# A change to a kernel

A Trainium2 kernel in raw Bass. Each change is traced through the code before it is run; then its result is given, and at the end why.

## The inputs

From the reference program:

~~~python
D_MODEL = 1024
BATCH = 1
SEQ = 256
DEPTH = 2
N_A_LAYERS = DEPTH // 2
N_B_LAYERS = DEPTH - N_A_LAYERS
LRU_WIDTH = D_MODEL
LRU_HEADS = 8
LRU_BLOCK = LRU_WIDTH // LRU_HEADS
CONV_WIDTH = 4
LRU_C = 8.0
ATTN_HEADS = 16
ATTN_HEAD_DIM = 64
ATTN_WIDTH = ATTN_HEADS * ATTN_HEAD_DIM
Q_BLOCK = 128
PEER_HEADS = 8
PEER_NKEYS = 128
PEER_EXPERTS = PEER_NKEYS * PEER_NKEYS
PEER_TOPK = 16
PEER_QDIM = 256
PEER_HALF = PEER_QDIM // 2
PEER_CHUNK = 128
PLE_DIM = 256
EPS = 1e-6
DEPTH_2 = 1
D_ATTN = D_MODEL // 2
HEAD_DIM_A = 64
N_HEADS_A = D_ATTN // HEAD_DIM_A
DILATED_PAIRS = ((128, 1), (512, 4), (2048, 16))
D_REC = D_MODEL - D_ATTN
HGRN_EXPAND = 128
N_HEADS_R = D_REC // HGRN_EXPAND
HEAD_DIM_R = D_REC // N_HEADS_R
HGRN_CHUNK = 32
D_FORGET = N_HEADS_R * HGRN_EXPAND
D_IN = 3 * D_ATTN + 2 * D_FORGET + 2 * D_REC
N_EXPERTS = 32
TOP_K = 4
D_FF = D_MODEL
SWIGLU_LIMIT = 7.0
SWIGLU_ALPHA = 1.702
MOE_BLOCK = 128
_drawn_inputs = setup_inputs
def setup_inputs(seed=0):
    out = dict(first_inputs(seed))
    for name, value in second_inputs(seed + 1).items():
        if name != "x":
            out[name + "_2"] = value
    return out
def setup_inputs(seed=0):
    import zlib
    import numpy as np
    out = dict(_drawn_inputs(seed))
    spreads = {}
    factors = {'a_b_r': 5.425,
     'a_b_i': 5.209,
     'norm_ffn': 2.799,
     'norm_ple': 4.641,
     'hgrn_lb_2': 3.028,
     'hgrn_norm_w_2': 2.674,
     'g_post_ffn_2': 3.97,
     'b_router_2': 2.669,
     'b_gu_2': 8.0,
     'b_down_2': 8.0}
    for name, (base, spread) in spreads.items():
        noise = np.random.default_rng([zlib.crc32(name.encode()), seed]).standard_normal(out[name].shape)
        drawn = base * np.exp(spread * noise) if base else spread * noise
        out[name] = __import__('jax').numpy.asarray(drawn.astype(out[name].dtype))
    for name, factor in factors.items():
        out[name] = (out[name] * factor).astype(out[name].dtype)
    return out
~~~

## The kernel

This version passes the check below. Parts that the changes do not touch are left out, as marked.

~~~python
from contextlib import ExitStack
import numpy as np
import concourse.bass as bass
from concourse import mybir
F32 = mybir.dt.float32
F32R = mybir.dt.float32r
U32 = mybir.dt.uint32
I32 = mybir.dt.int32
ALU = mybir.AluOpType
ACT = mybir.ActivationFunctionType
AX = mybir.AxisListType
P = 128
T = 256
TT = T // P
D = 1024
KC = D // P
# ... lines 17 to 20 left out
TOPK = 16
# ... lines 22 to 29 left out
PAIRS = PH * TT
X_BANK, OUT_BANK = (4, 2), (6, 0)
PICKS = PAIRS * TOPK
BATCH = 4
DIAGS = 8
# ... lines 35 to 49 stand in the diff
def stream_plan():
    first, ends, engine, nth = {}, [], [], []
    count = {"A": 0, "D": 0}
# ... lines 53 to 61 left out
VECS = ("norm_mix0", "norm_mix1", "kv_norm", "norm_ffn0", "norm_ffn1", "norm_ple0", "norm_ple1", "final_norm",
        "conv0", "conv1", "conv2", "conv3", "conv_b", "b_r", "b_i", "lam",
        "g_pre_mix", "g_post_mix", "g_pre_ffn", "g_post_ffn", "mix_norm", "c", "lb",
        "ada0", "ada1", "ada2", "ada3", "ada4", "ada5")
V = {n: i for i, n in enumerate(VECS)}
# ... lines 67 to 91 left out
def build(nc, d):
    FIRST, ENDS, TILE_ENGINE, TILE_NTH = stream_plan()
    def tile0(stage):
        s = FIRST[stage]
        return ENDS[s - 1] if s else 0
    with ExitStack() as ctx:
        def sb(name, shape, dt=F32):
            return ctx.enter_context(nc.sbuf_tensor(name, shape, dt))
        def sem(name):
            return ctx.enter_context(nc.semaphore(name))
        ring = sb("ring", [P, RING, SLOT])
        big = sb("big", [P, 32768])
        def region(at, *shape):
            n = int(np.prod(shape))
            v = big[:, at:at + n]
            if len(shape) == 2:
                return v.rearrange("p (a b) -> p a b", a=shape[0])
            if len(shape) == 3:
                return v.rearrange("p (a b c) -> p a b c", a=shape[0], b=shape[1])
            return v
        h = sb("h", [P, TT, D])
        xT = region(20480, KC, T)
# ... lines 114 to 128 left out
        gated = sb("gated", [P, PICKS])
# ... lines 130 to 140 left out
        psum = ctx.enter_context(nc.psum_tensor("psum", [P, 8, 512], F32))
        def V8(name):
            return vecs[:, V[name], :]
# ... lines 144 to 148 left out
        scores = region(112 * T, TT, 16, NK)
        qT = region(96 * T, 16, T)
# ... lines 151 to 157 stand in the diff
        pT = region(26624, 2, T)
        gate0 = region(27136, D)
        first = region(28672, 1, D)
        xT2 = region(2048, KC, T)
        kT = region(4096, KC, T)
        qbT = region(6144, KC, T)
# ... lines 164 to 167 left out
        lm = [region(at, 4, 384) for at in (22528, 24064, 0, 10240)]
        za = region(26624, 8, 384)
        zs = region(29696, 8, 384)
        row_f = region(29696, D)
        row_m, row_g = uv_more[:, 0:D], uv_more[:, D:2 * D]
# ... lines 173 to 178 stand in the diff
        gm, gf, rm, rf = (tiny[:, i, :] for i in (9, 10, 11, 12))
        qaT = region(4096, 4, T)
# ... lines 181 to 231 left out
        S = region(14144, TT, CAP)
# ... lines 233 to 249 left out
        loaded = [sem(f"half_loaded{i}") for i in range(2 * RING)]
        uv_loaded = [sem(f"uv_loaded{r}") for r in range(ROWS)]
        keys_loaded = sem("keys_loaded")
        x_back, rows_ready, gexp_in, gexp_out = sem("x_back"), sem("rows_ready"), sem("gexp_in"), sem("gexp_out")
        dots_ready, gelu_ready, gated_act = sem("dots_ready"), sem("gelu_ready"), sem("gated_act")
        gdiag_ready, v_done = sem("gdiag_ready"), sem("v_done")
        tile_done = sem("tile_done")
        act_took = sem("act_took")
        dve_took = sem("dve_took")
        x_loaded = sem("x_loaded")
        small_loaded = sem("small_loaded")
        var_ready, std_ready, hs_ready = sem("var_ready"), sem("std_ready"), sem("hs_ready")
        turned, xT_ready = sem("turned"), sem("xT_ready")
        pads_ready, conv_ready, spl_ready = sem("pads_ready"), sem("conv_ready"), sem("spl_ready")
        expl_ready = sem("expl_ready")
        tanh_ready, sqrt_ready, gated_ready = sem("tanh_ready"), sem("sqrt_ready"), sem("gated_ready")
        p_loaded, late_loaded = sem("p_loaded"), sem("late_loaded")
        z_done, zabs_ready, zs_ready, zlog_ready, lm_ready = sem("z_done"), sem("zabs_ready"), sem("zs_ready"), sem("zlog_ready"), sem("lm_ready")
        suffix_done, aexp_in, aexp_out, a_ready = sem("suffix_done"), sem("aexp_in"), sem("aexp_out"), sem("a_ready")
        o_done, o_taken = sem("o_done"), sem("o_taken")
# ... lines 270 to 276 stand in the diff
            "lb_in", "lb_sig", "f", "logf", "b", "exp", "kd")]
        kdt_done, kdt_taken, am_done, am_taken, delta_done, state_ready, ro_done = [sem(f"rec_{n}") for n in (
            "kdt_done", "kdt_taken", "am_done", "am_taken", "delta_done", "state", "out")]
        moe_loaded, logits_done, gexp2_in, gexp2_out, g_ready, gT_done, gT_ready, bd_done, act_ready, sig_ready = [
            sem(f"moe_{n}") for n in ("loaded", "logits", "exp_in", "exp_out", "gates", "gates_turned", "gatesT",
                                      "bias_out", "act", "sigmoid")]
        w_loaded = [sem(f"moe_w{i}") for i in range(HALVES)]
        w_free, w_here, cell_ready, cell_seen, cell_taken, first_ready = [sem(f"moe_{n}") for n in (
            "w_free", "w_here", "expert_ready", "expert_seen", "expert_taken", "first_onehot")]
        lasts_ready, sel4_done, xg_taken, xg_turned = [sem(f"moe_{n}") for n in (
            "last_blocks", "selection_spread", "rows_taken", "rows_turned")]
        nb_ready, start_done, sel_ready, table_done = [sem(f"moe_{n}") for n in (
            "nblocks", "starts", "selection", "table")]
        gate_up_done, gate_taken, gather_done, x_taken, S_ready, SG_ready, E_ready = [sem(f"moe_{n}") for n in (
            "gate_up", "gate_taken", "gather_done", "x_taken", "onehot", "gates_onehot", "bias_onehot")]
        turn_done, actT_taken, sgt_done, sgt_taken, out_taken, moe_done = [sem(f"moe_{n}") for n in (
            "act_turned", "act_taken", "sg_turned", "sg_taken", "out_taken", "done")]
# ... lines 294 to 299 stand in the diff
        last_gains = sem("last_gains")
        block = ctx.enter_context(nc.Block())
        @block.sync
        def _(sp):
            for t in range(TT):
                sp.dma_start(h[:, t, :], d["x"][0, t * P:(t + 1) * P, :]).then_inc(x_loaded, 16)
            def half(n, f, src, words=SLOT):
                at = f * words // 2
                sp.dma_start(ring[:, n % RING, at:at + words // 2], src[:, at:at + words // 2]).then_inc(
                    loaded[2 * (n % RING) + f], 16)
            def load(n, src, words=SLOT):
                b = n - RING
                for f in range(2):
                    if b >= 0 and f == 0:
                        sp.wait_ge(tile_done, ENDS[b])
                    half(n, f, src, words)
            def plain(stage, w):
                for s in range(w.shape[0]):
                    load(FIRST[stage] + s, w[s])
            def peer(l):
                plain(f"peer_q{l}", d["peer_wq"][l])
                plain(f"ple_gate{l}", d["ple_gate"][l])
# ... lines 322 to 331 stand in the diff
                load(FIRST["qkv"] + s, w)
            sp.wait_ge(tile_done, ENDS[FIRST["peer_q0"] + 3])
            sp.dma_start(keys[:], d["keys"][1]).then_inc(keys_loaded, 16)
            plain("bo", d["bo"])
# ... lines 336 to 342 stand in the diff
            sp.wait_ge(da_o, DIL_HEADS)
            for r in range(KC):
                sp.dma_start(wring[r], w[0, r]).then_inc(w_loaded[r], 16)
            for s in range(2):
                sp.wait_ge(tile_done, ENDS[FIRST["mix_out"] + s])
                for r in range(KC + 2 * s, KC + 2 * s + 2):
                    sp.dma_start(wring[r], w[0, r]).then_inc(w_loaded[r], 16)
            sp.wait_ge(lasts_ready, 1)
            for e in range(1, E2):
                last = sp.value_load(lasts[0:1, e:e + 1], min_val=0, max_val=BLOCKS - 2)
                for r in range(HALVES):
                    sp.wait_ge(w_free, last * HALVES + (r + 1))
                    sp.dma_start(wring[r], w[e, r]).then_inc(w_loaded[r], 16)
            for t in range(TT):
                sp.wait_ge(y_ready, t + 1)
                sp.dma_start(d["out"][0, t * P:(t + 1) * P, :], hs[:, t, :]).then_inc(out_stored, 16)
            sp.wait_ge(out_stored, 16 * TT)
        @block.tensor
        def _(pe):
# ... lines 362 to 365 left out
            def bank_free(m):
                if m >= 3:
                    pe.wait_ge(act_took if TILE_ENGINE[m - 3] == "A" else dve_took, TILE_NTH[m - 3])
            def features(stage, s, rhs, free=bank_free, extra=0, n=None, between=None):
                n = FIRST[stage] + s if n is None else n
                w = slot_in(n, extra).rearrange("p (k f) -> p k f", k=KC)
                m = ENDS[n - 1] if n else 0
                for t in range(2):
                    free(m + t)
                    for f in range(2):
                        c = (2 * t + f) * P
                        for k in range(KC):
                            mm = pe.matmul(psum[:, (m + t) % 3, f * T:(f + 1) * T], w[:, k, c:c + P], rhs[:, k, :],
                                           start=(k == 0), stop=(k == KC - 1))
                        if f:
                            mm.then_inc(tile_done, 1)
                        if between:
                            between(2 * t + f)
            def tokens(stage, s, lhs, free=bank_free, extra=0, n=None, between=None):
# ... lines 385 to 387 left out
                for t in range(TT):
                    free(m + t)
                    for k in range(KC):
                        mm = pe.matmul(psum[:, (m + t) % 3, :], lhs[:, k, t * P:(t + 1) * P], w[:, k, :],
                                       start=(k == 0), stop=(k == KC - 1))
                        if k == KC - 1:
# ... lines 394 to 405 left out
            def spread(n, vec, half, bank=3):
                if n >= 4:
                    pe.wait_ge(row_taken, n - 1)
                for k in range(4):
                    mm = pe.matmul(psum[:, bank, k * P:(k + 1) * P],
# ... lines 411 to 422 stand in the diff
                    if k % 4 == 0:
                        w = slot_in(n, halves=(k // 4,)).rearrange("p (k f) -> p k f", k=KC)
                    g = slice(32 * (k % 4), 32 * (k % 4) + 32)
# ... lines 426 to 433 stand in the diff
                mm.then_inc(mod_turned, 1)
# ... lines 435 to 459 stand in the diff
            def peer(l, i):
                turn(i)
                pe.wait_ge(xT_ready, 4 * (i + 1) + 4 * l)
                def turn_back(t):
                    for k in range(KC):
                        mm = pe.transpose(psum[:, X_BANK[t] + k // 4, (k % 4) * P:(k % 4 + 1) * P],
                                          xT[:, k, t * P:(t + 1) * P], ident)
                    mm.then_inc(x_back, 1)
                def mix_rows(n):
                    t, at = n // (PICKS // TT), n % (PICKS // TT)
                    pe.wait_ge(gdiag_ready, PICKS * l + n + 1)
                    for c in range(2):
                        mm = pe.matmul(psum[:, OUT_BANK[t] + c, :], gdiag[:, n % DIAGS, :],
                                       uv[(PICKS * l + n) % ROWS][:, D + c * 512:D + (c + 1) * 512],
                                       start=(at == 0), stop=(at == PICKS // TT - 1), skip_group_check=True)
                    mm.then_inc(v_done, 1)
                for s in range(4):
                    features(f"peer_q{l}", s, xT)
                    m = ENDS[FIRST[f"peer_q{l}"] + s] - 2
                    pe.wait_ge(keys_loaded, 16 * (l + 1))
                    pe.wait_ge(act_took, TILE_NTH[m - 1])
# ... lines 481 to 492 left out
                pe.wait_ge(act_took, TILE_NTH[ENDS[FIRST[f"peer_q{l}"] + 3] - 1])
# ... lines 494 to 506 left out
                for n in range(BATCH, PICKS):
# ... lines 508 to 516 left out
                    if n == 180 and l:
                        pe.wait_ge(gate0_ready, 4)
                        for half in range(2):
                            spread(half, V8("final_norm"), half, 6 + half)
# ... lines 521 to 524 left out
            def ple(l, i):
# ... lines 526 to 529 left out
                for s in range(2):
                    n = FIRST[f"ple_gate{l}"] + s
                    w = slot_in(n).rearrange("p (k f) -> p k f", k=KC)
                    m = ENDS[n] - 1
                    bank_free(m)
# ... lines 535 to 545 stand in the diff
                    pe.wait_ge(aexp_in, 8)
                elif g:
                    pe.wait_ge(zs_ready, g)
                pe.wait_ge(act_took, TILE_NTH[tile0("qkv") + (3 if g < 2 else 7)])
                for a in range(4 * g, 4 * g + 4):
                    r = slice(64 * (a % 2), 64 * (a % 2) + 64)
# ... lines 552 to 556 left out
            def suffix(g):
                pe.wait_ge(lm_ready, 2 if g < 2 else 4)
                for a in range(4 * g, 4 * g + 4):
# ... lines 560 to 562 left out
                    pe.matmul(z[:, 128:256], ones, lm[g][:, a % 4, 256:384], start=True, stop=False, skip_group_check=True)
                    pe.matmul(z, tri, lm[g][:, a % 4, :], start=False, stop=True, skip_group_check=True).then_inc(
# ... lines 565 to 575 left out
            tokens("qkv", 4, xT, between=lambda j: attention(8 + j))
            tokens("qkv", 5, xT, between=lambda j: attention(12 + j))
            pe.wait_ge(act_took, TILE_NTH[tile0("bo") - 1])
            for c in range(HEADS // 2):
# ... lines 580 to 584 left out
                for s in range(2):
                    a = 2 * c + s
                    o = psum[64 * s:64 * s + 64, 4 + c % 4, 0:256]
                    pe.matmul(o[:, 128:256], v_sb[:, 1, a * 64:a * 64 + 64], w_sb[:, a, 256:384],
                              start=True, stop=False, skip_group_check=True)
                    mm = pe.matmul(o, v_sb[:, 0, a * 64:a * 64 + 64], w_sb[:, a, 0:256],
                                   start=False, stop=True, skip_group_check=True)
# ... lines 592 to 595 left out
            peer(1, 4)
            ple(1, 5)
# ... lines 598 to 603 stand in the diff
                if a:
                    pe.wait_ge(kdt_taken, a)
# ... lines 606 to 614 left out
            def chunk(c):
                if c:
                    pe.wait_ge(state_ready, 4 * c)
                else:
                    pe.wait_ge(act_took, TILE_NTH[tile0("mix_in") + 5])
                    pe.wait_ge(kdt_taken, REC_HEADS)
                    pe.wait_ge(am_taken, 2 * REC_HEADS)
                for a in range(REC_HEADS):
                    r = slice(CHUNK * (c % 4), CHUNK * (c % 4) + CHUNK)
# ... lines 624 to 626 left out
            def rec_out(t):
                pe.wait_ge(state_ready, 16 * t + 12)
                for a in range(REC_HEADS):
                    o = psum[:, 6 + t, a * P:(a + 1) * P]
                    pe.matmul(o, am[:, a, t, :], vr[:, t, a * P:(a + 1) * P], start=True, stop=False,
                              skip_group_check=True)
# ... lines 633 to 648 left out
            tokens("mix_in", 2, xT)
            features("mix_in", 3, xT, between=decayed_keys)
            features("mix_in", 4, xT, between=recurrence)
            tokens("mix_in", 5, xT, between=lambda j: recurrence(4 + j))
            tokens("mix_in", 6, xT, between=lambda j: recurrence(8 + j))
            pe.wait_ge(ro_taken, 2)
            pe.wait_ge(act_took, TILE_NTH[tile0("mix_in") + 11])
            def dil_scores(a):
                if a >= 2:
                    pe.wait_ge(da_in, a - 1)
                r = slice(64 * (a % 2), 64 * (a % 2) + 64)
# ... lines 660 to 665 left out
            for a in range(DIL_HEADS):
                if a + 2 < DIL_HEADS:
                    dil_scores(a + 2)
                pe.wait_ge(da_p, a + 1)
# ... lines 670 to 678 stand in the diff
                c = slice(a * 64, a * 64 + 64)
                pe.matmul(psum[:, 7, 0:64], pmT[:, a % 2, 0:128], va[:, 0, c], start=True, stop=True)
# ... lines 681 to 687 stand in the diff
            pe.wait_ge(xT_ready, 36)
            def rows(n):
                for k in n:
                    spread(2 + k, (rm, gf, shift_f, rf)[k // 2], k % 2, 3 + 4 * (k % 2))
            tokens("mix_out", 0, xT, between=lambda j: rows(((0, 1), (2,), (3,), (4,))[j]))
            tokens("mix_out", 1, xT, between=lambda j: rows(((5, 6), (7,), (), ())[j]))
            pe.wait_ge(row_taken, 10)
            turn(8, ysb)
            def gather():
                for t in range(TT):
                    for c in range(2):
                        mm = pe.matmul(psum[CAP * c:CAP * (c + 1), 2, :], S[:, t, :], hs[:, t, c * 512:(c + 1) * 512],
                                       start=(t == 0), stop=(t == TT - 1), skip_group_check=True)
# ... lines 701 to 751 left out
            for t in range(TT):
                for c in range(2):
                    r = slice(E2 * (2 * t + c), E2 * (2 * t + c + 1))
                    pe.matmul(psum[:, 4 + 2 * t + c, :], gT4[r, :], bdn[r, :], start=True, stop=False,
                              skip_group_check=True)
# ... lines 757 to 765 left out
            with pe.Fori(0, n) as i:
# ... lines 767 to 797 left out
                for j in range(4):
                    pe.wait_ge(w_here, i * HALVES + (KC + j + 1))
# ... lines 800 to 810 left out
        def _(act):
            act.dma_start(small[:], d["small"]).then_inc(small_loaded, 16)
            act.dma_start(vecs[:], d["vecs"]).then_inc(small_loaded, 16)
            def tile_in(m, plus=0):
                act.wait_ge(tile_done, plus + (m + 1))
                return psum[:, m % 3, :]
            def root(n, t):
                act.wait_ge(var_ready, n + 1)
                act.activation(std[:, t:t + 1], ms[:, t:t + 1], ACT.Sqrt).then_inc(std_ready, 1)
            def roots(i):
                for t in range(TT):
                    root(2 * i + t, t)
            def take_row(n, row, half, bank=3):
                act.wait_ge(row_done, n + 1)
                act.activation(row[:, half * 512:(half + 1) * 512], psum[:, bank, :], ACT.Copy).then_inc(row_taken, 1)
            def two(x):
                return x.rearrange("p (a b) -> p a b", a=2)
# ... lines 828 to 842 stand in the diff
                                       bias=V8("b_r" if j < 8 else "b_i")[:, j % 8:j % 8 + 1])
                i.then_inc(act_took, 1)
            act.wait_ge(spl_ready, 2)
            act.activation(tiny[:, 1, :], V8("c"), ACT.Sigmoid).then_inc(cond_sig, 1)
            act.drain()
            for a in range(KC):
                i = act.activation(lru[5][:, a, :], lru[0][:, a, :], ACT.Exp, scale=tiny[:, 7, a:a + 1])
            i.then_inc(lru_exp, 1)
            for a in range(KC):
                i = act.activation(lru[2][:, a, :], lru[0][:, a, :], ACT.Tanh, scale=tiny[:, 6, a:a + 1])
# ... lines 853 to 863 stand in the diff
                    act.wait_ge(gexp_in, PAIRS * l + p + 1)
                    x = gexp[:, p * TOPK:(p + 1) * TOPK]
                    act.activation(x, x, ACT.Exp).then_inc(gexp_out, 1)
                def batch(at):
                    nth_batch = (PICKS * l + at) // BATCH
                    cols = slice(at, at + BATCH)
                    act.wait_ge(dots_ready, nth_batch + 1)
                    act.activation(gelu[:, cols], dots[:, cols], ACT.Gelu_apprx_tanh).then_inc(gelu_ready, 1)
                    act.wait_ge(gated_act, nth_batch + 1)
                    for n in range(at, at + BATCH):
                        if n >= DIAGS:
                            act.wait_ge(v_done, PICKS * l + n - DIAGS + 1)
                        act.activation(gdiag[:, n % DIAGS, :], ident, ACT.Copy,
                                       scale=gated[:, n:n + 1]).then_inc(gdiag_ready, 1)
                for s in range(4):
                    m = tile0(f"peer_q{l}") + 4 * s
                    for g in range(2):
                        act.activation(qT[:, 4 * s + 2 * g:4 * s + 2 * g + 2, :], two(tile_in(m + g)),
                                       ACT.Copy).then_inc(act_took, 1)
                    for t in range(TT):
                        act.activation(scores[:, t, 4 * s:4 * s + 4, :],
                                       tile_in(m + 2 + t).rearrange("p (a b) -> p a b", a=4), ACT.Copy).then_inc(act_took, 1)
# ... lines 886 to 890 left out
                for p in range(PAIRS):
                    for at in range(p * TOPK, (p + 1) * TOPK, BATCH):
                        if at:
                            batch(at)
                        if at == 136:
                            root(4 + 6 * l, 0)
                        if at == 168:
# ... lines 898 to 901 left out
                        if at == 184:
                            root(5 + 6 * l, 0)
                            if l:
                                for half in range(2):
                                    take_row(half, row_f, half, 6 + half)
                        if at == 188 and l:
# ... lines 908 to 913 stand in the diff
                root(6 + 7 * l, 1)
                m = tile0(f"ple_gate{l}")
# ... lines 916 to 924 stand in the diff
                act.activation(o, two(tile_in(m + g)), ACT.Copy).then_inc(act_took, 1)
            def take_values(g):
                act.activation(v_sb[:, g % 2, g // 2 * 512:g // 2 * 512 + 512], tile_in(m + 8 + g),
                               ACT.Copy).then_inc(act_took, 1)
# ... lines 929 to 960 left out
            for c in range(HEADS // 2):
                act.wait_ge(o_done, c + 1)
# ... lines 963 to 970 stand in the diff
            act.wait_ge(lb_in, 1)
            act.activation(tiny[:, 3, 0:4], tiny[:, 2, 0:4], ACT.Sigmoid).then_inc(lb_sig, 1)
            act.wait_ge(f_ready, 1)
            act.activation(b_, f_, ACT.Ln).then_inc(logf_ready, 1)
            act.activation(qrT[:, 0:2, :], two(tile_in(m + 2)), ACT.Sigmoid).then_inc(silu_sig, 1)
# ... lines 976 to 980 left out
            act.activation(qrT[:, 2:4, :], two(tile_in(m + 3)), ACT.Sigmoid).then_inc(silu_sig, 1)
            for g in range(2):
                act.activation(vr[:, g, :], tile_in(m + 4 + g), ACT.Copy).then_inc(act_took, 1)
            def take_keys(a):
                act.wait_ge(kdt_done, a + 1)
                act.activation(kdt[:, a], two(psum[:, 4, 0:T]), ACT.Copy).then_inc(kdt_taken, 1)
            for g in range(2):
                take_keys(2 * g)
                act.activation(kaT[:, 2 * g:2 * g + 2, :], two(tile_in(m + 6 + g)), ACT.Copy).then_inc(act_took, 1)
                take_keys(2 * g + 1)
            for g in range(2):
                act.activation(qaT[:, 2 * g:2 * g + 2, :], two(tile_in(m + 8 + g)), ACT.Copy).then_inc(act_took, 1)
            for g in range(2):
                act.activation(va[:, g, :], tile_in(m + 10 + g), ACT.Copy).then_inc(act_took, 1)
            for g in range(2):
                act.activation(gr[:, g, :], tile_in(m + 12 + g), ACT.Sigmoid).then_inc(silu_sig, 1)
            act.wait_ge(lb_in, 2)
# ... lines 998 to 1004 stand in the diff
                act.activation(y[:, 0:128], x[:, 0:128], ACT.Exp, bias=dnum[:, a, 0:1])
                act.activation(y[:, 128:384], x[:, 128:384], ACT.Exp, bias=dnum[:, a, 1:2]).then_inc(da_exp, 1)
            dil_exp(0)
            dil_exp(1)
            for a in range(DIL_HEADS):
                act.wait_ge(da_turned, a + 1)
# ... lines 1011 to 1017 stand in the diff
                for k in n:
                    take_row(2 + k, (row_m, row_g, row_s, row_o)[k // 2], k % 2, 3 + 4 * (k % 2))
            m = tile0("mix_out")
            take_rows((0, 1))
            act.activation(hs[:, 0, 0:512], tile_in(m), ACT.Square, accum_out=ss4[:, 0:1]).then_inc(out_square, 1)
            take_rows((2, 3))
            act.activation(hs[:, 1, 0:512], tile_in(m + 1), ACT.Square, accum_out=ss4[:, 1:2]).then_inc(out_square, 1)
            take_rows((4, 5, 6))
            act.activation(hs[:, 0, 512:1024], tile_in(m + 2), ACT.Square, accum_out=ss4[:, 2:3]).then_inc(out_square, 1)
            take_rows((7,))
            root(16, 0)
            root(17, 0)
            act.activation(hs[:, 1, 512:1024], tile_in(m + 3), ACT.Square, accum_out=ss4[:, 3:4]).then_inc(out_square, 1)
            root(18, 1)
            for b in range(2):
                act.wait_ge(turned, 32 + b + 1)
                for k in range(4 * b, 4 * b + 4):
                    j = act.activation(xT[:, k, 0:P], psum[:, 4 + b, (k % 4) * P:(k % 4 + 1) * P], ACT.Identity,
                                       scale=gf[:, k:k + 1], bias=shift_f[:, k:k + 1])
                j.then_inc(xT_ready, 1)
            root(19, 1)
# ... lines 1039 to 1045 left out
            act.activation(xg, psum[:, 2, :], ACT.Copy).then_inc(xg_taken, 1)
# ... lines 1047 to 1049 left out
            act.activation(gT[0:E2, 0:P], psum[0:E2, 7, 0:P], ACT.Copy).then_inc(gT_ready, 1)
            act.wait_ge(xg_turned, 1)
            act.activation(xgT.rearrange("p a b c -> p (a b c)"), psum[:, 3, :], ACT.Copy).then_inc(x_taken, 1)
            act.wait_ge(cell_ready, 1)
            n = act.value_load(blocks[0:1, 0:1], min_val=E2, max_val=BLOCKS - 1)
            with act.Fori(0, n) as i:
# ... lines 1056 to 1058 left out
                act.activation(xg, psum[:, 2, :], ACT.Copy).then_inc(xg_taken, 1)
                act.wait_ge(sgt_done, i + 1)
                act.activation(SGT, psum[:, 1, 0:T], ACT.Copy).then_inc(sgt_taken, 1)
                act.wait_ge(xg_turned, i + 2)
                act.activation(xgT.rearrange("p a b c -> p (a b c)"), psum[:, 3, :], ACT.Copy).then_inc(x_taken, 1)
                act.wait_ge(w_free, i * HALVES + HALVES)
                act.activation(Y, psum[:, 2, :], ACT.Copy).then_inc(out_taken, 1)
# ... lines 1066 to 1071 left out
        def _(dve):
            def tile_in(m, plus=0):
                dve.wait_ge(tile_done, plus + (m + 1))
                return psum[:, m % 3, :]
            def two(x):
                return x.rearrange("p (a b) -> p a b", a=2)
# ... lines 1078 to 1113 left out
            dve.memset(xb[:, :, 0:3], 0.0).then_inc(pads_ready, 1)
# ... lines 1115 to 1125 left out
            dve.tensor_tensor(t0, nl, V8("lam"), ALU.max).then_inc(spl_ready, 1)
# ... lines 1127 to 1143 left out
            dve.drain()
            dve.scalar_tensor_tensor(tiny[:, 6, :], pl, 8.0, nl, ALU.mult, ALU.add)
# ... lines 1146 to 1152 stand in the diff
                        w = V8(f"conv{3 - j}")[:, a:a + 1]
                        if j == 0:
                            dve.tensor_scalar(o, x, w, V8("conv_b")[:, a:a + 1], ALU.mult, ALU.add)
# ... lines 1156 to 1161 left out
            dve.wait_ge(act_took, TILE_NTH[tile0("a_gates") + 7])
            dve.wait_ge(conv_ready, 8)
            dve.tensor_tensor(lru[4], lru[1], xc, ALU.mult)
            dve.memset(unit[:], 1.0)
            dve.memset(cond[:], 0.0)
            dve.wait_ge(cond_sig, 1)
            dve.drain()
            dve.tensor_tensor(cond[:, :, 0:1], tiny[:, 1, :].unsqueeze(2), V8("c").unsqueeze(2),
                              ALU.mult).then_inc(cond_ready, 1)
            dve.wait_ge(lru_exp, 1)
            dve.scalar_tensor_tensor(lru[4], lru[5], 1.0, lru[4], ALU.add, ALU.mult)
            dve.wait_ge(tanh_ready, 1)
            dve.scalar_tensor_tensor(lru[5], lru[5], 1.0, lru[2], ALU.add, ALU.mult)
            dve.drain()
            dve.tensor_scalar(lru[0], lru[5], -1.0, 1.0, ALU.mult, ALU.add)
            dve.wait_ge(sqrt_ready, 1)
            dve.tensor_tensor(lru[1], lru[3], lru[4], ALU.mult)
            dve.drain()
# ... lines 1180 to 1186 stand in the diff
                    x = tile_in(m + g)
                    o = h[:, g % 2, (g // 2) * 512:(g // 2 + 1) * 512]
                    dve.tensor_tensor(o, o, x, ALU.add).then_inc(dve_took, 1)
                    if g >= 2:
# ... lines 1191 to 1203 stand in the diff
                sflat = scores.rearrange("p a b c -> p (a b c)")
                iota16 = iota[:, 0:TOPK]
                wflat, cflat = work.rearrange("p a b -> p (a b)"), cand.rearrange("p a b -> p (a b)")
                def best16(vals, idx, src, spare):
# ... lines 1208 to 1210 left out
                    dve.match_replace(out=spare, in_to_replace=vals[:, 0:8], in_values=src, imm_value=NEG)
                    dve.drain()
                    yield 1
                    dve.max(vals[:, 8:16], spare)
                    dve.drain()
                    dve.max_index(idx[:, 8:16], vals[:, 8:16], spare)
                def topk(p):
                    dve.wait_ge(act_took, TILE_NTH[tile0(f"peer_q{l}") + 4 * (p % PH // 2) + 2 + p // PH])
                    for half in range(2):
                        at = (2 * p + half) * P
                        yield from best16(sv[:, half, :], si[:, half, :], sflat[:, at:at + P],
# ... lines 1222 to 1261 left out
                def first_tile():
                    dve.wait_ge(v_done, PICKS * l + PICKS // TT)
# ... lines 1264 to 1326 left out
                dve.wait_ge(v_done, PICKS * (l + 1))
# ... lines 1328 to 1334 left out
            def ple(l, i):
                gains(i, V8(f"norm_ple{l}"), tiles=(1,))
                m = tile0(f"ple_gate{l}")
                dve.wait_ge(prod_done, 2 * l + 2)
                for c in range(2):
                    dve.wait_ge(act_took, TILE_NTH[m + c])
                    o = slice(c * 512, (c + 1) * 512)
# ... lines 1342 to 1352 left out
                    inverse(15, 1)
                scaled(1)
# ... lines 1355 to 1360 stand in the diff
                heads = slice(4 * g, 4 * g + 4)
                x, z = (v[:, 4 * (g % 2):4 * (g % 2) + 4, :] for v in (za, zs))
# ... lines 1363 to 1388 left out
            add_to_residual("bo", 4)
            peer(1, 4)
# ... lines 1391 to 1396 stand in the diff
            dve.tensor_scalar(tiny[:, 4, 0:4], tiny[:, 3, 0:4], -1.0, 1.0, ALU.mult, ALU.add)
            dve.drain()
            dve.wait_ge(act_took, TILE_NTH[m + 1])
# ... lines 1400 to 1418 left out
            for g in range(2):
                dve.wait_ge(silu_sig, g + 1)
                o = qrT[:, 2 * g:2 * g + 2, :]
                dve.tensor_tensor(o, o, two(psum[:, (m + 2 + g) % 3, :]), ALU.mult).then_inc(dve_took, 1)
# ... lines 1423 to 1461 left out
            for g in range(2):
                dve.wait_ge(silu_sig, g + 3)
# ... lines 1464 to 1516 left out
            divided(DIL_HEADS - 1)
            dve.drain()
# ... lines 1519 to 1525 stand in the diff
            dve.tensor_tensor(rf, gate_f, V8("g_post_ffn"), ALU.mult)
            dve.drain().then_inc(rows_known, 1)
# ... lines 1528 to 1533 left out
            gains(7, V8("mix_norm"))
            m = tile0("mix_out")
            for g in range(4):
                t, c = g % 2, slice((g // 2) * 512, (g // 2 + 1) * 512)
                x = tile_in(m + g)
# ... lines 1539 to 1641 left out
            with dve.Fori(0, n) as i:
# ... lines 1643 to 1655 left out
                dve.wait_ge(w_free, i * HALVES + KC)
# ... lines 1657 to 1676 left out
        def _(pool):
            for l in range(2):
                table = d[f"peer_uv{l}"]
                pool.wait_ge(x_back, TT * l + 1)
                for n in range(PICKS):
# ... lines 1682 to 1684 left out
                    if n >= ROWS:
                        pool.wait_ge(v_done, g - ROWS + 1)
# ... lines 1687 to 1760 left out
~~~

## The check

Each version is built for the chip and then run in the instruction-level simulator with its race detector on. The run must end, and the outputs must be finite and agree with the reference within bounds. A version can fail by a data race, a semaphore race, a deadlock, NaN or inf, wrong values, a read of memory that it has not written, or a refusal by the build. The simulator fills memory that was never written with NaN and refuses most reads of bytes that still belong to an earlier tile. The race detector takes semaphore waits and drains, with what follows from them, as order. Queue order serves between TensorE's matmuls and transposes, except in the row-tile case below; on another engine it does not order a compute instruction's write after an earlier compute instruction's read, whatever the distance. It also counts as data races, when nothing orders them, two engines on one PSUM bank and 32-partition quadrant, reads included; two matmuls from different row tiles of one tiling mode into one bank and quadrant; and two Pool instructions in which different Q7 cores both read or both write the same 16 partitions, the cores being counted from each operand's start partition. A wait on an engine's compute instruction covers its earlier compute instructions. Most reads of SBUF or PSUM bytes last written under another tensor's name are refused, padding included.

## Change 1, to the kernel above

~~~diff
--- before.py
+++ after.py
@@ -35,15 +35,16 @@
 NEG = -3.0e38
 SC = 0.125
 STREAM = (
-    ("a_in", 4, "AA"), ("a_gates", 1, "A" * 8), ("ada", 4, "A"), ("a_out", 2, "DD"),
+    ("a_x", 2, "AA"), ("a_gates", 1, "A" * 8), ("a_y", 2, "AA"), ("a_out", 2, "DD"),
     ("peer_q0", 4, "AAAA"),
     ("ple_gate0", 2, "A"),
     ("qkv", 6, "AA"), ("bo", 2, "DD"),
     ("peer_q1", 4, "AAAA"),
     ("ple_gate1", 2, "A"),
-    ("mix_in", 7, ("AA", "DD", "AA", "AA", "AA", "AA", "DD")), ("ada_more", 8, "A"), ("mix_out", 2, "DD"),
+    ("mix_in", 7, ("AA", "DD", "AA", "AA", "AA", "AA", "DD")), ("ada_more", 4, "A"), ("mix_out", 2, "DD"),
 )
 MIX = (4, 3, 5, 1, 0, 2, 6)
+GATES = (0, 1, 2, 4, 5, 6, 3, 7)
 CAP = 64
 BLOCKS = E2 + T * 4 // CAP
 HALVES = 12
@@ -151,7 +152,7 @@
         gy = region(2048, KC, T)
         xb = region(4096, KC, T + 3)
         xc = region(4096 + KC * (T + 3), KC, T)
-        lru = [region(8448 + 2048 * i, KC, T) for i in range(6)]
+        lru = [region(8448 + 2048 * i, KC, T) for i in range(5)] + [region(22528, KC, T)]
         gate_sb = region(2048, TT, D)
         ple_t = region(4096, TT, D)
         proj_w = region(24576, 2, D)
@@ -173,6 +174,7 @@
         row_s, row_o = keys[:, 0:D], keys[:, D:2 * D]
         modv = sb("modv", [P, 48])
         cond = sb("cond", [P, KC, 32])
+        side = [region(at, 4, 512) for at in (6144, 8192, 10240, 14336, 16384, 18432, 24576, 30720)]
         unit = sb("unit", [P, 1])
         mod_rows = sb("mod_rows", [P, 2, 512])
         shift_m, scale_m, gate_m, shift_f, scale_f, gate_f = (modv[:, 8 * i:8 * i + 8] for i in range(6))
@@ -270,7 +272,7 @@
         cond_sig, cond_ready, row_done, row_taken = (
             sem("cond_sig"), sem("cond_ready"), sem("row_done"), sem("row_taken"))
         mod_turned = sem("mod_turned")
-        silu_sig, silu_taken = sem("silu_sig"), sem("silu_taken")
+        silu_sig = sem("silu_sig")
         da_done, da_in, da_exp, da_p, da_turned, da_copied, da_o, da_taken = [sem(f"dil_{n}") for n in (
             "scores", "max", "exp", "probs", "turned", "copied", "out", "taken")]
         lb_in, lb_sig, f_ready, logf_ready, b_ready, eb_ready, kd_ready = [sem(f"rec_{n}") for n in (
@@ -294,6 +296,8 @@
         member_ready, counts_done, ranks_done = sem("moe_member"), sem("moe_counts"), sem("moe_ranks")
         rankT_done, out_square, acc_square = sem("moe_ranks_turned"), sem("out_square"), sem("acc_square")
         y_ready, out_stored = sem("y_ready"), sem("out_stored")
+        side_loaded = [sem(f"side_loaded{i}") for i in range(4)]
+        cond_took, aside_done = sem("cond_took"), sem("aside_done")
         rows_known, lru_exp, ro_taken = sem("rows_known"), sem("lru_exp"), sem("rec_out_taken")
         gate0_done, gate0_ready, prod_done, prod_taken = (
             sem("gate0_done"), sem("gate0_ready"), sem("prod_done"), sem("prod_taken"))
@@ -322,10 +326,14 @@
                 sp.wait_ge(tile_done, ENDS[FIRST[f"peer_q{l}"] + 3])
                 sp.dma_start(proj_w, d["ple_proj"][l].rearrange("p (k f) -> p k f", k=2)).then_inc(p_loaded, 16)
                 sp.dma_start(pT, d["pT"][l]).then_inc(p_loaded, 16)
-            plain("a_in", d["a_in"])
+                sp.wait_ge(v_done, PICKS * (l + 1))
+                for r in range(8):
+                    sp.dma_start(side[r], d["ada"][4 * l + r // 2, :, r % 2 * 2048:r % 2 * 2048 + 2048].rearrange(
+                        "p (k f) -> p k f", k=4)).then_inc(side_loaded[r // 2], 16)
+            plain("a_x", d["a_in"][2:4])
             load(FIRST["a_gates"], d["a_gates"], words=16 * P)
             sp.dma_start(keys[:], d["keys"][0]).then_inc(keys_loaded, 16)
-            plain("ada", d["ada"][0:4])
+            plain("a_y", d["a_in"][0:2])
             plain("a_out", d["a_out"])
             peer(0)
             for s, w in enumerate((d["kv"][0], d["bq"][0], d["kv"][1], d["bq"][1], d["kv"][2], d["kv"][3])):
@@ -336,7 +344,7 @@
             peer(1)
             for s in range(7):
                 load(FIRST["mix_in"] + s, d["mix_in"][MIX[s]])
-            plain("ada_more", d["ada"][4:12])
+            plain("ada_more", d["ada"][8:12])
             plain("mix_out", d["mix_out"])
             w = d["moe"]
             sp.wait_ge(ro_done, 2)
@@ -411,12 +419,8 @@
                                    vec[:, 4 * half + k:4 * half + k + 1].to_broadcast([P, P]), ident,
                                    start=True, stop=True)
                 mm.then_inc(row_done, 1)
-            def ada_slot(s):
-                if s < 4:
-                    return FIRST["ada"] + s
-                return FIRST["ada_more"] + s - 4
             def condition(s):
-                n = ada_slot(s)
+                n = FIRST["ada_more"] + s - 8
                 m = ENDS[n] - 1
                 bank_free(m)
                 for k in range(KC):
@@ -426,8 +430,20 @@
                     mm = pe.matmul(psum[g, m % 3, :], cond[:, k, :], w[:, k, :], start=(k < 4), stop=(k >= 4),
                                    skip_group_check=True)
                 mm.then_inc(tile_done, 1)
+            def condition_aside(s, bank):
+                for k in range(KC):
+                    r = 2 * (s % 4) + k // 4
+                    if k % 4 == 0:
+                        pe.wait_ge(side_loaded[s % 4], 32 * (s // 4 + 1))
+                    g = slice(32 * (k % 4), 32 * (k % 4) + 32)
+                    mm = pe.matmul(psum[g, bank, :], cond[:, k, :], side[r][:, k % 4, :], start=(k < 4), stop=(k >= 4),
+                                   skip_group_check=True)
+                mm.then_inc(aside_done, 1)
             def turn_condition(s):
-                pe.wait_ge(act_took, TILE_NTH[ENDS[ada_slot(s)] - 1])
+                if s >= 8:
+                    pe.wait_ge(act_took, TILE_NTH[ENDS[FIRST["ada_more"] + s - 8] - 1])
+                else:
+                    pe.wait_ge(cond_took, s + 1)
                 for j in range(4):
                     mm = pe.matmul(psum[:, 3, 4 * s + j:4 * s + j + 1], mod_rows[:, s % 2, j * P:(j + 1) * P], unit[:],
                                    start=True, stop=True)
@@ -435,25 +451,20 @@
             pe.wait_ge(small_loaded, 32)
             turn(0)
             pe.wait_ge(xT_ready, 4)
-            for s in range(4):
-                features("a_in", s, xT)
+            for s in range(2):
+                features("a_x", s, xT)
             w = slot_in(FIRST["a_gates"])
             m = tile0("a_gates")
-            for g in range(8):
+            for i, g in enumerate(GATES):
                 pe.wait_ge(conv_ready, min(2 * (g % 4) + 2, 8))
-                bank_free(m + g)
+                bank_free(m + i)
                 for f in range(2):
                     j = 2 * g + f
-                    mm = pe.matmul(psum[:, (m + g) % 3, f * T:(f + 1) * T], w[:, j * P:(j + 1) * P],
+                    mm = pe.matmul(psum[:, (m + i) % 3, f * T:(f + 1) * T], w[:, j * P:(j + 1) * P],
                                    xc[:, j % 8, :], start=True, stop=True)
                 mm.then_inc(tile_done, 1)
-            pe.wait_ge(cond_ready, 1)
-            for s in range(4):
-                condition(s)
-                if s >= 2:
-                    turn_condition(s - 2)
-            turn_condition(2)
-            turn_condition(3)
+            for s in range(2):
+                features("a_y", s, xT)
             pe.wait_ge(gated_ready, 1)
             for s in range(2):
                 tokens("a_out", s, lru[5])
@@ -535,11 +546,23 @@
                     for k in range(KC):
                         mm = pe.matmul(psum[:, m % 3, :], xT[:, k, P:T], w[:, k, :], start=(k == 0), stop=(k == KC - 1))
                     mm.then_inc(tile_done, 1)
+                pe.wait_ge(cond_ready, 1)
+                spare = ENDS[FIRST[f"ple_gate{l}"] + 1] % 3
+                condition_aside(4 * l, 6)
+                condition_aside(4 * l + 1, 7)
+                turn_condition(4 * l)
+                condition_aside(4 * l + 2, spare)
+                turn_condition(4 * l + 1)
                 pe.wait_ge(prod_taken, 2 * l + 2)
+            def last_condition(l):
+                turn_condition(4 * l + 2)
+                condition_aside(4 * l + 3, ENDS[FIRST[f"ple_gate{l}"] + 1] % 3)
+                turn_condition(4 * l + 3)
             peer(0, 1)
             ple(0, 2)
             turn(3, first, (0,))
             turn(3, hs, (1,))
+            last_condition(0)
             pe.wait_ge(xT_ready, 20)
             def att_scores(g):
                 if g == 2:
@@ -598,6 +621,7 @@
             pe.wait_ge(late_loaded, 32)
             turn(6, first, (0,))
             turn(6, hs, (1,))
+            last_condition(1)
             pe.wait_ge(xT_ready, 32)
             def decayed_keys(a):
                 pe.wait_ge(kd_ready, 3 * a + 3)
@@ -670,9 +694,10 @@
                 for j in range(3):
                     mm = pe.transpose(psum[:, 6, j * P:(j + 1) * P], em[:, a % 2, j * P:(j + 1) * P], ident)
                 mm.then_inc(da_turned, 1)
-                condition(a + 4)
-                if a:
-                    turn_condition(a + 3)
+                if a % 2 == 0:
+                    condition(8 + a // 2)
+                else:
+                    turn_condition(8 + a // 2)
                 pe.wait_ge(da_copied, a + 1)
                 if a:
                     pe.wait_ge(da_taken, a)
@@ -681,7 +706,6 @@
                 pe.matmul(psum[:, 7, 64:128], pmT[:, a % 2, 128:256], va[:, 0, c], start=True, stop=False)
                 pe.matmul(psum[:, 7, 64:128], pmT[:, a % 2, 256:384], va[:, 1, c], start=False, stop=True).then_inc(
                     da_o, 1)
-            turn_condition(11)
             pe.wait_ge(da_taken, DIL_HEADS)
             pe.wait_ge(rows_known, 1)
             turn(7, ylow)
@@ -828,15 +852,13 @@
             roots(0)
             act.wait_ge(spl_ready, 1)
             act.activation(tiny[:, 1, :], tiny[:, 0, :], ACT.Exp, scale=-1.0).then_inc(expl_ready, 1)
-            m = tile0("a_in")
+            m = tile0("a_x")
+            act.wait_ge(pads_ready, 1)
             for g in range(4):
-                act.activation(gy[:, 2 * g:2 * g + 2, :], two(tile_in(m + g)), ACT.Gelu_apprx_tanh).then_inc(act_took, 1)
-            act.wait_ge(pads_ready, 1)
-            for g in range(4, 8):
-                act.activation(xb[:, 2 * g - 8:2 * g - 6, 3:3 + T], two(tile_in(m + g)), ACT.Copy).then_inc(act_took, 1)
+                act.activation(xb[:, 2 * g:2 * g + 2, 3:3 + T], two(tile_in(m + g)), ACT.Copy).then_inc(act_took, 1)
             m = tile0("a_gates")
-            for g in range(8):
-                x = tile_in(m + g)
+            for n, g in enumerate(GATES):
+                x = tile_in(m + n)
                 for f in range(2):
                     j = 2 * g + f
                     i = act.activation(lru[j // 8][:, j % 8, :], x[:, f * T:(f + 1) * T], ACT.Sigmoid,
@@ -853,11 +875,9 @@
             i.then_inc(tanh_ready, 1)
             act.wait_ge(tanh_ready, 1)
             act.activation(lru[3], lru[2], ACT.Sqrt).then_inc(sqrt_ready, 1)
-            for s in range(4):
-                x = tile_in(tile0("ada") + s)
-                if s >= 2:
-                    act.wait_ge(mod_turned, s - 1)
-                act.activation(mod_rows[:, s % 2, :], x, ACT.Copy).then_inc(act_took, 1)
+            m = tile0("a_y")
+            for g in range(4):
+                act.activation(gy[:, 2 * g:2 * g + 2, :], two(tile_in(m + g)), ACT.Gelu_apprx_tanh).then_inc(act_took, 1)
             def peer(l, i):
                 roots(i)
                 def exponents(p):
@@ -908,6 +928,11 @@
                             root(12, 0)
                     if p + 2 < PAIRS:
                         exponents(p + 2)
+            def take_aside(s, bank):
+                act.wait_ge(aside_done, s + 1)
+                if s >= 2:
+                    act.wait_ge(mod_turned, s - 1)
+                act.activation(mod_rows[:, s % 2, :], psum[:, bank, :], ACT.Copy).then_inc(cond_took, 1)
             def ple(l):
                 act.wait_ge(v_done, PICKS * (l + 1))
                 act.dma_start(late, d["late"]).then_inc(late_loaded, 16)
@@ -916,9 +941,15 @@
                 for g in range(2):
                     act.activation(gate_sb[:, 1, g * 512:(g + 1) * 512], tile_in(m + g),
                                    ACT.Sigmoid).then_inc(act_took, 1)
+                take_aside(4 * l, 6)
+                take_aside(4 * l + 1, 7)
+                root(7 + 7 * l, 1)
+                take_aside(4 * l + 2, ENDS[FIRST[f"ple_gate{l}"] + 1] % 3)
+                if l:
+                    root(15, 1)
+                take_aside(4 * l + 3, ENDS[FIRST[f"ple_gate{l}"] + 1] % 3)
             peer(0, 1)
             ple(0)
-            root(7, 1)
             m = tile0("qkv")
             def take_features(g):
                 o = (kT, qbT)[g // 2 % 2][:, 4 * (g // 4) + 2 * (g % 2):4 * (g // 4) + 2 * (g % 2) + 2, :]
@@ -963,8 +994,6 @@
                 act.activation(oT[:, c, :], psum[:, 4 + c % 4, 0:256], ACT.Copy).then_inc(o_taken, 1)
             peer(1, 4)
             ple(1)
-            for n in range(14, 16):
-                root(n, 1)
             m = tile0("mix_in")
             for g in range(2):
                 act.activation(frT[:, 2 * g:2 * g + 2, :], two(tile_in(m + g)), ACT.Sigmoid).then_inc(act_took, 1)
@@ -998,7 +1027,7 @@
             act.activation(hst[:, 0:8], hst[:, 0:8], ACT.Sqrt).then_inc(lb_sig, 1)
             def take_condition(s):
                 act.wait_ge(mod_turned, s - 1)
-                act.activation(mod_rows[:, s % 2, :], tile_in(tile0("ada_more") + s - 4), ACT.Copy).then_inc(act_took, 1)
+                act.activation(mod_rows[:, s % 2, :], tile_in(tile0("ada_more") + s - 8), ACT.Copy).then_inc(act_took, 1)
             def dil_exp(a):
                 act.wait_ge(da_in, a + 1)
                 x, y = sm[:, a % 2, :], em[:, a % 2, :]
@@ -1011,7 +1040,8 @@
                 act.activation(pmT[:, a % 2, :], psum[:, 6, 0:384], ACT.Copy).then_inc(da_copied, 1)
                 if a + 2 < DIL_HEADS:
                     dil_exp(a + 2)
-                take_condition(a + 4)
+                if a % 2 == 0:
+                    take_condition(8 + a // 2)
             act.wait_ge(lb_in, 3)
             act.activation(hst[:, 8:24], hst[:, 8:24], ACT.Sqrt).then_inc(lb_sig, 1)
             def take_rows(n):
@@ -1146,7 +1176,7 @@
             dve.drain()
             dve.tensor_scalar(tiny[:, 7, :], tiny[:, 6, :], -2.0, None, ALU.mult).then_inc(spl_ready, 1)
             for g in range(4):
-                dve.wait_ge(act_took, 5 + g)
+                dve.wait_ge(act_took, 1 + g)
                 for j in range(4):
                     for a in (2 * g, 2 * g + 1):
                         x, o = xb[:, a, 3 - j:3 - j + T], xc[:, a, :]
@@ -1180,7 +1210,11 @@
             for a in range(KC):
                 dve.tensor_tensor_scan(lru[4][:, a, :], lru[0][:, a, :], lru[1][:, a, :], 0.0, ALU.mult, ALU.add)
             dve.drain()
-            dve.tensor_tensor(lru[5], lru[4], gy, ALU.mult).then_inc(gated_ready, 1)
+            for g in range(4):
+                k = slice(2 * g, 2 * g + 2)
+                dve.wait_ge(act_took, TILE_NTH[tile0("a_y") + g])
+                i = dve.tensor_tensor(lru[5][:, k, :], lru[4][:, k, :], gy[:, k, :], ALU.mult)
+            i.then_inc(gated_ready, 1)
             def add_to_residual(stage, i):
                 m = tile0(stage)
                 for g in range(4):
@@ -1191,13 +1225,10 @@
                         dve.drain()
                         normed(i, g % 2)
             def modulation(part):
-                c = (slice(0, 16), slice(16, 48))[part]
+                c = slice(16 * part, 16 * part + 16)
                 avec = vecs[:, V["ada0"]:V["ada0"] + 6, :].rearrange("p a b -> p (a b)")
-                dve.wait_ge(mod_turned, (4, 12)[part])
+                dve.wait_ge(mod_turned, 4 * part + 4)
                 dve.tensor_tensor(modv[:, c], psum[:, 3, c], avec[:, c], ALU.add)
-            modulation(0)
-            dve.drain()
-            dve.scalar_tensor_tensor(gm, scale_m, 1.0, V8("g_pre_mix"), ALU.add, ALU.mult)
             add_to_residual("a_out", 1)
             def peer(l, i):
                 gains(i, V8(f"norm_ffn{l}"))
@@ -1355,6 +1386,9 @@
             peer(0, 1)
             ple(0, 2)
             gains(3, V8("kv_norm"), gain2=V8("norm_mix1"))
+            modulation(0)
+            dve.drain()
+            dve.scalar_tensor_tensor(gm, scale_m, 1.0, V8("g_pre_mix"), ALU.add, ALU.mult)
             dve.wait_ge(late_loaded, 16)
             mask = late[:, C_MASK:C_MASK + 384]
             def stick(g):
@@ -1391,6 +1425,7 @@
             ple(1, 5)
             dve.tensor_tensor(tiny[:, 2, 0:4], V8("lb")[:, 0:4], V8("lb")[:, 4:8], ALU.subtract).then_inc(lb_in, 1)
             gains(6, gm, shift=shift_m)
+            modulation(1)
             m = tile0("mix_in")
             dve.memset(am, 0.0)
             dve.wait_ge(lb_sig, 1)
@@ -1519,7 +1554,7 @@
             dil_squares(1)
             dve.drain()
             dve.tensor_scalar(hst[:, 8:24], hst[:, 8:24], 1.0 / 64, EPS, ALU.mult, ALU.add).then_inc(lb_in, 1)
-            modulation(1)
+            modulation(2)
             dve.drain()
             dve.scalar_tensor_tensor(gf, scale_f, 1.0, V8("g_pre_ffn"), ALU.add, ALU.mult)
             dve.tensor_tensor(rm, gate_m, V8("g_post_mix"), ALU.mult)
~~~

### Trace

1. The hunks, in order.
- STREAM: `a_in` is split into `a_x` and `a_y`, `ada` goes, `ada_more` has 4 slots, and `GATES` is new.
- `lru[5]` moves to words 22528..24576.
- `side`: eight 2048-word views of `big`.
- `silu_taken` goes; `side_loaded`, `cond_took` and `aside_done` come.
- SP: side loads after `v_done`; the stage loads are reordered.
- PE: `condition_aside` in banks 6, 7 and spare; `last_condition`; gate order; fewer conditions in the dilated loop.
- ACT: `xb` before `gy`, `take_aside`, moved roots.
- DVE: convolution waits, `gated` in four parts, `modulation` in three parts.

2. First stages. `a_x` loads `d["a_in"][2:4]`, the old slots 2 and 3. ACT fills `xb[:, 2g:2g+2]`, and DVE waits `act_took` at 1+g. Formerly the same data came with counts 5..8, now 1..4. `pads_ready` still precedes the first `xb` write.

3. Gates. i=0 uses g=0 and needs conv_ready 2. i=3 uses g=4, whose xc blocks are 0 and 1. i=6 uses g=3 and needs 8. i=7 uses g=7. PE uses bank (m+i)%3, and ACT reads `tile_in(m + n)` with the same list. Outputs go by j=2g+f, and DVE waits for all eight tiles. The permutation agrees on both engines.

4. Does `lru[5]` destroy xT before `a_y`? xT is 20480..22528. `lru[5]` begins at 22528, and lru[4] ends at 18688. The old lru[5] ended at 20736 and would have overlapped xT; the new one does not.

5. The `a_y` cycle. PE needs bank frees from gate tiles; ACT reaches gelu after `sqrt_ready`, which needs DVE's `lru_exp` and tanh work. DVE then waits for `a_y` tiles only after its scan. No backward edge appears. For g=3 DVE waits for the fourth gelu and multiplies blocks 6..7; `gated_ready` sits on the last product, covering its earlier ones. A drain separates the scan's writes from these reads.

6. SP. `sp.wait_ge(v_done, PICKS * (l + 1))` is 256 for l=0 and 512 for l=1. Both ple_gate slots and `proj_w` were queued earlier, so the peer stage does not need anything behind this wait. qkv or mix_in loads wait behind it, and PE uses them only after ple. No deadlock follows. Each pair r=2q, 2q+1 adds 32 to `side_loaded[q]`; PE waits 32 then 64. The second round starts after v_done 512, long after the first wait passed, so no increment can be confused.

7. Overlaps of `side`: 6144..12288, 14336..20480, 24576..26624, 30720..32768. `gate_sb` is 2048..4096, `ple_t` 4096..6144, `pT` 26624..27136, `gate0` 27136..28160, `first` 28672..29696, xT 20480..22528: all clear. Scores reach 32768, but their top-k reads lead to the gates, gdiag and v_done. Expert rows in `big` are read by the dot products and mixing matmuls that v_done also follows.

8. Is `side[6]` safe on `proj_w`, also 24576..26624? The SP wait covers a projection matmul issued before the last `mix_rows`, not one issued later in `ple`. The matmuls are in left-out lines. DVE waits `prod_done` at 2l+2, and PE waits `prod_taken` at 2l+2 before `turn(3, first, (0,))`. ACT takes turned tile 0 from banks 4 and 5 in the last part, so a tile-1 turn may use others, which allows the projection to stand earlier. The deciding position is not printed; no fault is established, but this remains the weak point.

9. PE and ACT handshake for l=0. Asides 0 and 1 go to banks 6 and 7; ACT takes them, cond_took 1 and 2. `turn_condition(0)` needs 1; aside 2 goes to spare; turn 1 gives mod_turned 2. ACT take 2 needs mod_turned 1, take 3 needs 2. `last_condition` turns 2 after cond_took 3, then writes spare again, then turns 3 after cond_took 4. Each reuse of `mod_rows` and the bank is closed.

10. Spare bank. With E the end of ple_gate, gate tiles sit in (E-2)%3 and (E-1)%3, so E%3 differs. The next stage's tile E uses that bank, but PE has already waited for cond_took. Four start matmuls hit four different quadrants and k=4..7 accumulate there; all 128 rows are written. The four row groups of the output are column tiles, not row tiles.

11. Roots. ACT does root 7 before take 2; for l=1 it does 14, then 15 before take 7. DVE reaches these variances from gate tiles already delivered by ACT. `turn(6)` needs them, and ACT does not wait on `turn(6)` before supplying them. No cycle closes.

12. Bank 3. Peer tile 1 keeps x in banks 2 and 3; conditions now write columns 0..32 only after each peer, so nothing is overwritten between. `modulation(0)` waits 4 and reads 0..16; `modulation(1)` waits 8 and reads 16..32; `modulation(2)` waits 12 and reads 32..48. `gm` is computed before `gains(6, gm)`.

13. kT, qbT and the attention scratch reuse side words. Their writes follow qkv or attention tiles, issued on PE after `last_condition(0)`. In layer 1 `dve.memset(am, 0.0)` follows `modulation(1)`, whose mod_turned 8 follows every aside matmul. That closes the independent memset whatever its location.

14. Dilated loop. a=0 does condition 8, a=1 turns 8, a=6 does 11, a=7 turns 11. ACT takes at even a with `mod_turned` 7..10, each met by a previous turn. The removed trailing turn is replaced by the a=7 trip.

15. The riskiest new access is the side[6] load over `proj_w`; the printed closing line is `sp.wait_ge(v_done, PICKS * (l + 1))`, sufficient if the last projection is issued before it. The other traced changes close. The forecast is a pass, with a data race on `proj_w` as the alternative.

Verdict before the run: it passes the check (chance of passing: 64 in 100).

### Result

The version passed the check. It also gave the right result on a Trainium2 chip.

## Why change 1 passed

A near version failed with a data race:

~~~text
RaceCondition: Single-core race (core 0)
WRITE(big) without proper synchronization with prior op READ(big) which is PE instruction #105, but this WRITE is only synchronized with PE instructions through #96.
Prior Instruction I-2186 :  PE Matmult out=[dt.float32@psum_set+256:[[4096, 128], [1, 256]]] in=[dt.float32@big_set+20480:[[32768, 128], [1, 256]], dt.float32@ring_set+4224:[[8192, 128], [1, 128]]] start_tensor_calc=True stop_tensor_calc=False tile_size=(128, 128) tile_position=(0, 0) 
[cut]
~~~

From that version to this one:

~~~diff
--- before.py
+++ after.py
@@ -153,5 +153,5 @@
         xb = region(4096, KC, T + 3)
         xc = region(4096 + KC * (T + 3), KC, T)
-        lru = [region(8448 + 2048 * i, KC, T) for i in range(6)]
+        lru = [region(8448 + 2048 * i, KC, T) for i in range(5)] + [region(22528, KC, T)]
         gate_sb = region(2048, TT, D)
         ple_t = region(4096, TT, D)
@@ -273,5 +273,5 @@
             sem("cond_sig"), sem("cond_ready"), sem("row_done"), sem("row_taken"))
         mod_turned = sem("mod_turned")
-        silu_sig, silu_taken = sem("silu_sig"), sem("silu_taken")
+        silu_sig = sem("silu_sig")
         da_done, da_in, da_exp, da_p, da_turned, da_copied, da_o, da_taken = [sem(f"dil_{n}") for n in (
             "scores", "max", "exp", "probs", "turned", "copied", "out", "taken")]
~~~

The easiest break is the buffer under the postponed `a_y` tiles. The change makes PE read `xT` (20480..22528 of `big`) after the gates. ACT, meanwhile, needs only the gate tiles and DVE's small vectors before its Exp into `lru[5]`. With `region(8448 + 2048 * i, KC, T) for i in range(6)`, `lru[5]` is 18688..20736, so its last block, a=7, is exactly 20480..20736, block 0 of `xT`. In the old order this was safe because every `a_in` matmul preceded the gate tiles ACT waited for.

`[region(22528, KC, T)]` starts where `xT` ends and reaches 24576. The near version lacks that line. Its message shows a PE read at `big_set+20480` with weights at `ring_set+4224` and output at `psum_set+256`. This is ring slot 1, second feature block, bank 0: the first `a_y` tile, index 12. The writer, ordered only through PE #96, is not named; it is likely ACT's Exp of block 7.

The code's addresses and the message decide the case: a write needs a wait covering another engine's earlier reads of those words. Each of the four later `gated` writes waits through `act_took` only for its own `a_y` tile and the earlier ones; the write of blocks 6..7 follows all four.

The trace in hindsight. The forecast was right. Step 4 decided it: it gave the old end 20736, the `xT` range and the new start 22528, the exact overlap in the near run. Step 5 is false in "which needs DVE's `lru_exp` and tanh work": `lru_exp` and `tanh_ready` are incremented by ACT's own Exp and Tanh, and the printed wait on DVE there is `spl_ready`. Step 13 is false in "kT, qbT and the attention scratch reuse side words": `kT` is 4096..6144 and `side` begins at 6144, so `kT` shares none. Step 8 rested on left-out projection lines and guessed at their position; step 7's "Expert rows in `big`" also rests on unprinted lines. The pass settles for the simulator the doubt about `side[6]` over `proj_w`; the printed lines do not show why.

To carry over. When a matmul stage is moved later, compare the word range of its input with every buffer that other engines write in the interval, down to the last block.
